# A change to a kernel

A Trainium2 kernel in Tile. Each change is traced through the code before it is run; then its result is given, and at the end why.

## The inputs

From the reference program:

~~~python
D_MODEL = 1024
BATCH = 1
SEQ = 256
DEPTH = 2
GRID_W = 64
CTX_LEN = 256
N_EVEN = (DEPTH + 1) // 2
N_ODD = DEPTH // 2
EPS = 1e-6
ROPE_BASE = 10000.0
CHUNK = 128
Q_BLOCK = 128
RET_HEADS = 8
RET_DK = 64
RET_DV = 64
RET_WIDTH = RET_HEADS * RET_DV
SSD_HEADS = 8
SSD_HEADDIM = 64
SSD_INNER = SSD_HEADS * SSD_HEADDIM
SSD_GROUPS = 2
SSD_STATE = 128
SSD_CONV = 5
CONV_CH = SSD_INNER + 2 * SSD_GROUPS * SSD_STATE
IN0_SPLITS = [RET_WIDTH, 2 * RET_WIDTH, 3 * RET_WIDTH, 4 * RET_WIDTH, 4 * RET_WIDTH + SSD_INNER, 4 * RET_WIDTH + SSD_INNER + CONV_CH]
IN0_WIDTH = 4 * RET_WIDTH + SSD_INNER + CONV_CH + 2 * SSD_HEADS
MIX0_WIDTH = RET_WIDTH + SSD_INNER
MLA_HEADS = 16
QK_NOPE = 64
QK_ROPE = 32
V_HEAD = 64
KV_RANK = 256
Q_RANK = 768
IN1_WIDTH = Q_RANK + KV_RANK + QK_ROPE
MLA_WIDTH = MLA_HEADS * V_HEAD
_FF_CEIL = -(-8 * D_MODEL // 3)
D_FF = -(-_FF_CEIL // 256) * 256
kernel_name = 'hybrid_retention_ssd_mla_prefix_dit'
~~~

The reference program's inputs, by name, type and shape:

~~~text
x: float32 [1, 256, 1024]
c: float32 [1, 1024]
ctx: float32 [1, 256, 1024]
c_ctx: float32 [1024]
w_ada: float32 [2, 1024, 6144]
b_ada: float32 [2, 6144]
w_ffn_gate: float32 [2, 1024, 2816]
w_ffn_up: float32 [2, 1024, 2816]
w_ffn_down: float32 [2, 2816, 1024]
ret_ssd_w_in: float32 [1, 1024, 3600]
ssd_conv_w: float32 [1, 5, 1024]
ssd_conv_b: float32 [1, 1024]
ssd_dt_bias: float32 [1, 2, 8]
ssd_a_log: float32 [1, 2, 8]
ssd_d: float32 [1, 8]
ssd_norm_w: float32 [1, 512]
ret_decay_logit: float32 [1, 2, 8]
ret_gn_w: float32 [1, 512]
ret_ssd_w_out: float32 [1, 1024, 1024]
mla_w_in: float32 [1, 1024, 1056]
mla_q_norm_w: float32 [1, 768]
mla_w_uq: float32 [1, 768, 1536]
mla_kv_norm_w: float32 [1, 256]
mla_w_ukv: float32 [1, 256, 2048]
mla_w_out: float32 [1, 1024, 1024]
final_norm_w: float32 [1024]
~~~

## The kernel

This version passes the check below. Parts that the changes do not touch are left out, as marked.

~~~python
from contextlib import ExitStack
from collections import deque
import numpy as np
import concourse.bass as bass
import concourse.tile as tile
from concourse import mybir
from concourse._compat import with_exitstack
F32 = mybir.dt.float32
F32R = mybir.dt.float32r
I32 = mybir.dt.int32
AF = mybir.ActivationFunctionType
ALU = mybir.AluOpType
AX = mybir.AxisListType
PSUM = bass.MemoryType.PSUM
EPS = 1e-6
NHEAP = 75
LA = 4
LD = 2
PVD = 1
F1 = 3
AS = 1
F2 = 6
MS = {mybir.EngineType.PE}
NRAW = 4
CTX = (0, 256)
LAT = (256, 512)
PC, PBA, PCW, PCB, PGN, PSN, PD, PDT, PAL, PDL, PQN, PKN, PFN = 0, 16, 112, 152, 160, 164, 168, 172, 188, 204, 220, 226, 228
PID, PS2, PS8 = 236, 364, 366
NPRM = 374
CPM, CPR, CEB, CLO = 0, 128, 256, 258
NCST = 386
MAGIC = 0x5F3759DF
class Feed:
    def __init__(self, nc, rawp, tile):
        self.nc, self.rawp, self.tile = nc, rawp, tile
        self.loads, self.units = [], []
        self.raw, self.parts = {}, {}
        self.nl = self.ns = self.nu = 0
        self.last = {}
    def add(self, ap, parts):
        li, c = len(self.loads), 0
        self.loads.append((ap, sum(parts)))
        for n in parts:
            self.last[li] = len(self.units)
            self.units.append((li, c, n))
            c += n
    def load_to(self, li):
        while self.nl <= min(li, len(self.loads) - 1):
            ap, n = self.loads[self.nl]
            t = self.rawp.tile([128, 2112], F32, tag="raw", name="raw")
            self.nc.sync.dma_start(out=t[:, 0:n], in_=ap)
            self.raw[self.nl] = t
            self.nl += 1
    def split_to(self, u, eng=None):
        while self.ns <= min(u, len(self.units) - 1):
# ... lines 56 to 58 left out
            hi, lo = self.tile("wh", F32R), self.tile("wl", F32R)
# ... lines 60 to 66 left out
    def get(self, la):
        u = self.nu
        self.nu += 1
        self.split_to(u + la)
        return self.parts.pop(u)
@with_exitstack
def hybrid_kernel(ctx, tc, xin, prm_in, cst_in, ph_in, wad0, wadr, wad, wv, win0, win, wo0, wgu, wdn, wi1, wukv, wuq, wo1, out, dbg=None):
    nc = tc.nc
    PE, DVE, ACT, POOL = nc.tensor, nc.vector, nc.scalar, nc.gpsimd
    dbg = dbg or {}
    CSE, GSE = DVE, DVE
    cpool = ctx.enter_context(tc.tile_pool(name="cpool", bufs=1))
    small = ctx.enter_context(tc.tile_pool(name="small", bufs=24))
    rawp = ctx.enter_context(tc.tile_pool(name="rawp", bufs=NRAW))
    heap = ctx.enter_context(tc.tile_pool(name="heap", bufs=NHEAP))
    dram = ctx.enter_context(tc.tile_pool(name="dram", bufs=1, space=bass.MemoryType.DRAM))
    psp = ctx.enter_context(tc.tile_pool(name="psp", bufs=8, space=PSUM))
    def T(nm, dt=F32):
        return heap.tile([128, 528], dt, tag="t", name=nm)[:, 0:512]
    def B(nm):
        return psp.tile([128, 512], F32, tag="b", name=nm)
    def S(nm, n=96, dt=F32):
        return small.tile([128, 96], dt, tag="s", name=nm)[:, 0:n]
    def dump(name, src, rows=128):
        if name in dbg:
            nc.sync.dma_start(out=dbg[name], in_=src)
    prm = cpool.tile([128, NPRM], F32, tag="prm", name="prm")
    cst = cpool.tile([128, NCST], F32, tag="cst", name="cst")
    ones = cpool.tile([128, 128], F32, tag="ones", name="ones")
    ident = prm[:, PID:PID + 128]
    feed = Feed(nc, rawp, lambda nm, dt: heap.tile([128, 528], dt, tag="t", name=nm))
# ... lines 98 to 106 left out
    def add_ffn(i):
        for half in range(2):
            for m in range(11):
                feed.add(wgu[i, half * 11 + m], K8 * 2)
            for m in range(8):
                feed.add(wdn[i, half * 8 + m], [512, 512, 384])
# ... lines 113 to 122 left out
    add_ffn(1)
    def split(x, nm, cols=(0, 512)):
        c0, c1 = cols
        hi, lo = T(nm + "h", F32R), T(nm + "l", F32R)
        ACT.copy(hi[:, c0:c1], x[:, c0:c1])
        DVE.tensor_tensor(lo[:, c0:c1], x[:, c0:c1], hi[:, c0:c1].bitcast(F32), op=ALU.subtract)
        return hi, lo
    def mm3(ps, wh, wl, xh, xl, first, last):
        PE.matmul(ps, wh, xh, start=first, stop=False)
        PE.matmul(ps, wh, xl, start=False, stop=False)
        PE.matmul(ps, wl, xh, start=False, stop=last)
    def gemm(x, nk, cols=(0, 512)):
        c0, c1 = cols
        ps = B("g")
        for k in range(nk):
            if k % 4 == 0:
                wh, wl = feed.get(LA)
            xh, xl = x[k]
            w = slice((k % 4) * 128, (k % 4 + 1) * 128)
            mm3(ps[:, c0:c1], wh[:, w], wl[:, w], xh[:, c0:c1], xl[:, c0:c1], k == 0, k == nk - 1)
        return ps
    def gemm_group(x, nk, n_t, cols=(0, 512), on_k=None):
        cols = cols if isinstance(cols, list) else [cols] * n_t
        w = [[feed.get(0) for _ in range((nk + 3) // 4)] for _ in range(n_t)]
        pss = [B("g") for _ in range(n_t)]
        for k in range(nk):
            if on_k:
                on_k(k)
            if k == nk - 1:
                feed.split_to(feed.nu - 1 + LA)
            xh, xl = x[k]
            s = slice((k % 4) * 128, (k % 4 + 1) * 128)
            for n, ps in enumerate(pss):
                c0, c1 = cols[n]
                wh, wl = w[n][k // 4]
                mm3(ps[:, c0:c1], wh[:, s], wl[:, s], xh[:, c0:c1], xl[:, c0:c1], k == 0, k == nk - 1)
        return pss
    def rsqrt(x, n):
        i = S("ri", n, I32)
        DVE.tensor_scalar(out=i, in0=x.bitcast(I32), scalar1=1, scalar2=None, op0=ALU.logical_shift_right)
        r = S("rj", n, I32)
        DVE.tensor_scalar(out=r, in0=i, scalar1=-1, scalar2=MAGIC, op0=ALU.mult, op1=ALU.add)
        r = r.bitcast(F32)
        for a, b, c in ((0.5, None, -1.5), (0.375 ** 0.5, -1.25 / 0.375 ** 0.5, 1.875)):
            t, r2 = S("rt", n), S("rr", n)
            DVE.scalar_tensor_tensor(out=t, in0=r, scalar=a if b else -a, in1=r, op0=ALU.mult, op1=ALU.mult)
            DVE.tensor_tensor(t, t, x, op=ALU.mult)
            if b:
                DVE.scalar_tensor_tensor(out=t, in0=t, scalar=b, in1=t, op0=ALU.add, op1=ALU.mult)
            DVE.scalar_tensor_tensor(out=r2, in0=t, scalar=abs(c), in1=r, op0=ALU.add, op1=ALU.mult)
            r = r2
        return r
    def softplus(x, n):
        na, e, d, s, z, t, m = (S("sp%d" % i, n) for i in range(7))
        DVE.scalar_tensor_tensor(out=na, in0=x, scalar=-1.0, in1=x, op0=ALU.mult, op1=ALU.min)
        ACT.activation(e, na, AF.Exp)
        DVE.tensor_scalar(out=d, in0=e, scalar1=2.0, scalar2=None, op0=ALU.add)
        DVE.reciprocal(d, d)
        DVE.tensor_tensor(s, e, d, op=ALU.mult)
        DVE.tensor_tensor(z, s, s, op=ALU.mult)
        DVE.tensor_scalar(out=t, in0=z, scalar1=1.0 / 15, scalar2=None, op0=ALU.mult)
        for c in (13, 11, 9, 7, 5, 3):
            DVE.scalar_tensor_tensor(out=t, in0=t, scalar=1.0 / c, in1=z, op0=ALU.add, op1=ALU.mult)
        DVE.scalar_tensor_tensor(out=t, in0=t, scalar=1.0, in1=s, op0=ALU.add, op1=ALU.mult)
        DVE.tensor_scalar(out=m, in0=x, scalar1=0.0, scalar2=None, op0=ALU.max)
        r = S("spr", n)
        DVE.scalar_tensor_tensor(out=r, in0=t, scalar=2.0, in1=m, op0=ALU.mult, op1=ALU.add)
        return r
    def bcast_rows(r, nch):
        ps = B("rb")
        for c in range(nch):
            PE.matmul(ps[:, c * 128:(c + 1) * 128], r[:, c:c + 1].to_broadcast([128, 128]), ident, start=True, stop=True)
        return ps
    def rstd(sumsqs, chunks, n):
        ps = B("st")
        nch = len(chunks)
        ms = None
        for i, q in enumerate(sumsqs):
            o = i * nch
            for j, c in enumerate(chunks):
                PE.matmul(ps[:, o + j:o + j + 1], q[:, c * 128:(c + 1) * 128], ones[:, 0:1], start=True, stop=True)
            m = S("ms", nch)
            if ms is None:
                DVE.tensor_scalar(out=m, in0=ps[:, o:o + nch], scalar1=1.0 / n, scalar2=EPS, op0=ALU.mult, op1=ALU.add)
            else:
                DVE.scalar_tensor_tensor(out=m, in0=ps[:, o:o + nch], scalar=1.0 / n, in1=ms, op0=ALU.mult, op1=ALU.add)
            ms = m
        return bcast_rows(rsqrt(ms, nch), nch)
    class SumSq:
        def __init__(self, cols):
            self.cols, self.acc = cols, []
        def add(self, x, last=False):
            c0, c1 = self.cols
            q = T("sq")
            ACT.activation(q[:, c0:c1], x[:, c0:c1], AF.Square)
            if last or not self.acc:
                self.acc.append(q)
            else:
                POOL.tensor_tensor(self.acc[0][:, c0:c1], self.acc[0][:, c0:c1], q[:, c0:c1], op=ALU.add)
    mod = [cpool.tile([128, 48, 2], F32, tag="mod%d" % l, name="mod%d" % l) for l in range(2)]
    badj = cpool.tile([128, 2, 48], F32, tag="badj", name="badj")
    csil = cpool.tile([128, 8, 32], F32, tag="csil", name="csil")
    piece_in, piece_ps = {}, {}
    def piece_load(k):
        piece_in[k] = [T("pc") for _ in range(4)]
        for g in range(4):
            nc.sync.dma_start(out=piece_in[k][g], in_=wad0[k, g])
    def piece_mm(k):
        t = piece_in.pop(k)
        ps = piece_ps[k] = B("ad")
        for i in range(2):
            for g in range(4):
                PE.matmul(ps[32 * g:32 * g + 32, 0:256], csil[:, 2 * g + i, :], t[g][:, i * 256:i * 256 + 256], start=(i == 0), stop=(i == 1), tile_position=(0, 32 * g))
    def piece_sel(k):
        ev = T("adev")
        ACT.copy(ev[:, 0:256], piece_ps.pop(k)[:, 0:256])
        p2 = B("ad2")
        for b in range(2):
            PE.matmul(p2[:, 2 * b:2 * b + 2], ev[:, b * 128:(b + 1) * 128], prm[:, PS2:PS2 + 2], start=True, stop=True)
        m = mod[0][:, 0:16, :].rearrange("p (s k) r -> p s k r", s=2)[:, :, k, :]
        bb = badj[:, 0, 0:16].rearrange("p (s k) -> p s k", s=2)[:, :, k:k + 1]
        DVE.tensor_tensor(m, p2[:, 0:4].rearrange("p (s r) -> p s r", s=2), bb.to_broadcast([128, 2, 2]), op=ALU.add)
# ... lines 245 to 247 left out
    def ada_load(n=1):
        for _ in range(n):
# ... lines 250 to 252 left out
            if i < 16 or i >= 32:
                r = rawp.tile([128, 2112], F32, tag="raw", name="ar")
# ... lines 255 to 264 left out
        ps = B("ad")
# ... lines 266 to 288 left out
    def ada_all():
        for i in range(5):
            yield from ada_gen(i)
            ada_done[0] = i + 1
    ada_it = ada_all()
    def ada_step(n=1):
        for _ in range(n):
            next(ada_it, None)
    def ada_until(i):
        while ada_done[0] < i:
            if next(ada_it, "end") == "end":
                break
    def modulate(h, rb, l, shift, scale, parts, x):
        c0, c1 = parts[0][0], parts[-1][1]
        def on_k(k):
            u, a, hi, lo = T("nu"), T("na"), T("xh", F32R), T("xl", F32R)
            DVE.tensor_tensor(u[:, c0:c1], h[k][:, c0:c1], rb[:, 0:c1 - c0], op=ALU.mult)
            for p, q, r in parts:
                sc, sh = mod[l][:, scale * 8 + k, r:r + 1], mod[l][:, shift * 8 + k, r:r + 1]
                ACT.activation(hi[:, p:q], u[:, p:q], AF.Identity, bias=sh, scale=sc)
                DVE.tensor_scalar(out=a[:, p:q], in0=u[:, p:q], scalar1=sc, scalar2=sh, op0=ALU.mult, op1=ALU.add)
            DVE.tensor_tensor(lo[:, c0:c1], a[:, c0:c1], hi[:, c0:c1].bitcast(F32), op=ALU.subtract)
            x.append((hi, lo))
        return on_k
    BOTH = [(0, 256, 1), (256, 512, 0)]
    LATP = [(256, 512, 0)]
# ... lines 315 to 325 left out
    cc = prm[:, PC:PC + 16]
    th = S("th", 16)
    ACT.activation(th, cc, AF.Tanh, scale=0.5)
    DVE.tensor_scalar(out=th, in0=th, scalar1=0.5, scalar2=0.5, op0=ALU.mult, op1=ALU.add)
# ... lines 330 to 332 left out
        DVE.tensor_scalar(out=badj[:, :, o:o + 8], in0=badj[:, :, o:o + 8], scalar1=1.0, scalar2=None, op0=ALU.add)
    with tc.manual_schedule(engines=MS):
        sps = [B("st") for _ in range(4)]
        acc = [None, None]
        NS = 2
# ... lines 338 to 353 left out
        ms = S("ms", 4)
# ... lines 355 to 360 left out
        rb = bcast_rows(r, 4)
        piece_sel(0)
        rs = T("rs")
        ACT.copy(rs, rb)
        DVE.tensor_tensor(h[0], h[0], rb, op=ALU.mult)
        rb = None
        for k in range(1, 8):
            POOL.tensor_tensor(h[k], h[k], rs, op=ALU.mult)
    x0 = []
    def on_k(k):
        a, hi, lo = T("na"), T("xh", F32R), T("xl", F32R)
        for p, q, r in BOTH:
            sc, sh = mod[0][:, 8 + k, r:r + 1], mod[0][:, k, r:r + 1]
            ACT.activation(hi[:, p:q], h[k][:, p:q], AF.Identity, bias=sh, scale=sc)
            DVE.tensor_scalar(out=a[:, p:q], in0=h[k][:, p:q], scalar1=sc, scalar2=sh, op0=ALU.mult, op1=ALU.add)
        DVE.tensor_tensor(lo, a, hi.bitcast(F32), op=ALU.subtract)
        x0.append((hi, lo))
    gps = [B("g") for _ in range(6)]
    def group_mm(k):
        xh, xl = x0[k]
        w = [feed.get(2) for _ in range(2)]
        for n, ps in enumerate(gps):
            wh, wl = w[n // 3]
            sl = slice((n % 3) * 128, (n % 3 + 1) * 128)
            mm3(ps, wh[:, sl], wl[:, sl], xh, xl, k == 0, k == 7)
# ... lines 386 to 409 left out
    la_r = cpool.tile([128, 16], F32, tag="lar", name="la_r")
    nd = S("nd", 16)
    DVE.tensor_scalar(out=nd, in0=prm[:, PDL:PDL + 16], scalar1=-1.0, scalar2=None, op0=ALU.mult)
    spd = softplus(nd, 16)
    DVE.tensor_scalar(out=la_r, in0=spd, scalar1=-1.0, scalar2=None, op0=ALU.mult)
    na = cpool.tile([128, 16], F32, tag="na", name="na")
    ACT.activation(na, prm[:, PAL:PAL + 16], AF.Exp)
    DVE.tensor_scalar(out=na, in0=na, scalar1=-1.0, scalar2=None, op0=ALU.mult)
    def silu(u, eng):
        t = T("th")
        ACT.activation(t, u, AF.Tanh)
        if eng is DVE:
            DVE.scalar_tensor_tensor(out=u, in0=t, scalar=1.0, in1=u, op0=ALU.add, op1=ALU.mult)
        else:
            ACT.activation(t, t, AF.Copy, bias=1.0)
            eng.tensor_tensor(u, u, t, op=ALU.mult)
    chalf = cpool.tile([128, 48], F32, tag="chalf", name="chalf")
    DVE.tensor_scalar(out=chalf, in0=prm[:, PCW:PCW + 48], scalar1=0.5, scalar2=None, op0=ALU.mult)
    def conv(m, src, eng=None):
        eng = eng or DVE
        acc = T("cv")
        w = lambda d: chalf[:, 5 * m + d:5 * m + d + 1]
        ACT.activation(acc, src, AF.Identity, bias=chalf[:, 40 + m:41 + m], scale=w(2))
        a3 = acc.rearrange("p (s t) -> p s t", s=2)
        p3 = src.rearrange("p (s t) -> p s t", s=2)
        for d in (0, 1, 3, 4):
            o = d - 2
            lo, hi = max(0, -o), 256 - max(0, o)
            eng.scalar_tensor_tensor(out=a3[:, :, lo:hi], in0=p3[:, :, lo + o:hi + o], scalar=w(d), in1=a3[:, :, lo:hi], op0=ALU.mult, op1=ALU.add)
        return acc
    vc = [T("vc") for _ in range(4)]
    dtr = S("dtr", 64).rearrange("p (c n) -> p c n", c=4)
    wvp = [feed.get(0) for _ in range(8)]
    xbc = []
    for c in range(4):
# ... lines 445 to 457 left out
        for hf in range(2):
# ... lines 459 to 463 left out
            DVE.tensor_tensor(vc[c][:, hf * 256:(hf + 1) * 256].rearrange("p (n d) -> p n d", n=4), v3,
                              sm.unsqueeze(2).to_broadcast([128, 4, 64]), op=ALU.add)
            DVE.tensor_tensor(dtr[:, c, hf * 8:hf * 8 + 8], ps[:, 256:264], prm[:, PDT + hf * 8:PDT + hf * 8 + 8], op=ALU.add)
    wvp = vps = ps = None
    for c in range(4):
        dump("vc%d" % c, vc[c])
    dump("x0h", x0[0][0].bitcast(F32))
    tri = T("tri")
    nc.sync.dma_start(out=tri, in_=ph_in[0])
    rop = T("rop")
    nc.sync.dma_start(out=rop, in_=ph_in[1])
    efc, ebc = T("ef"), T("eb")
    nc.sync.dma_start(out=efc, in_=ph_in[2])
    nc.sync.dma_start(out=ebc, in_=ph_in[3])
    spt = softplus(dtr.rearrange("p c n -> p (c n)"), 64)
    dt = cpool.tile([128, 4, 16], F32, tag="dt", name="dt")
    DVE.tensor_copy(dt, spt.rearrange("p (c n) -> p c n", c=4))
    la = cpool.tile([128, 4, 16], F32, tag="la", name="la")
    DVE.tensor_tensor(la, dt, na.unsqueeze(1).to_broadcast([128, 4, 16]), op=ALU.mult)
    ddt = cpool.tile([128, 4, 8], F32, tag="ddt", name="ddt")
    DVE.tensor_tensor(ddt, dt[:, :, 0:8], dt[:, :, 8:16], op=ALU.subtract)
    cum = cpool.tile([128, 4, 16], F32, tag="cum", name="cum")
    tot = cpool.tile([128, 4, 16], F32, tag="tot", name="tot")
    wj = cpool.tile([128, 4, 16], F32, tag="wj", name="wj")
    etot = cpool.tile([128, 4, 16], F32, tag="etot", name="etot")
    cumd = dram.tile([24, 512], F32, tag="cumd", name="cumd")
    wfar = cpool.tile([128, 16], F32, tag="wfar", name="wfar")
# ... lines 491 to 508 left out
        DVE.tensor_scalar(out=cx[0:8, 128:256], in0=cumr[0:8, 384:512], scalar1=cumr[0:8, 383:384], scalar2=None, op0=ALU.add)
        DVE.tensor_scalar(out=cx[32:40, 256:384], in0=cumr[32:40, 256:384], scalar1=cumr[32:40, 384:385], scalar2=None, op0=ALU.add)
# ... lines 511 to 514 left out
        DVE.tensor_tensor(wj, tot, cum, op=ALU.subtract)
        ACT.activation(wj, wj, AF.Exp)
        DVE.tensor_tensor(wj, wj, dt, op=ALU.mult)
# ... lines 518 to 538 left out
    xst = []
    def xs_transpose():
        for c in range(4):
            ps = B("tp")
            for m in range(4):
                PE.transpose(ps[:, m * 128:(m + 1) * 128], xbc[m][:, c * 128:(c + 1) * 128], ident)
            t = T("xst")
            ACT.copy(t, ps)
            xst.append(t)
            yield
    yssd = []
    xm = [None] * 8
    raw = {}
    ysp = [None]
    def ssd_scores(g):
        bm, cm = xbc[4 + g], xbc[6 + g]
        res = []
        for parts in (((0, 0, 512),), ((1, 0, 512),), ((2, 256, 512), (3, 256, 512))):
            ps = B("sc")
            o = 0
            for j, i0, i1 in parts:
                PE.matmul(ps[:, o:o + i1 - i0], bm[:, j * 128:(j + 1) * 128], cm[:, i0:i1], start=True, stop=True)
                o += i1 - i0
            t = T("sc")
            ACT.copy(t, ps)
            res.append(t)
        xbc[4 + g] = xbc[6 + g] = None
        return res
    bcs = {}
    def bc_load(hd):
        for d in range(3):
            bcs[hd, d] = T("bc")
            nc.sync.dma_start(out=bcs[hd, d], in_=cumd[8 * d + hd:8 * d + hd + 1, :].to_broadcast([128, 512]))
    def ssd_mask(hd, sc):
        if hd < 7:
            bc_load(hd + 1)
        u = [bcs.pop((hd, d)) for d in range(3)]
        M, sel = T("M"), T("sel")
        v4 = lambda t: t.rearrange("p (c i) -> p c i", c=4)
        v22 = lambda t: t.rearrange("p (a b i) -> p a b i", a=2, b=2)
        POOL.tensor_tensor(v4(M), v4(u[0]), cum[:, :, hd:hd + 1].to_broadcast([128, 4, 128]), op=ALU.subtract)
        for c in range(4):
            cc = slice(c * 128, (c + 1) * 128)
            DVE.scalar_tensor_tensor(out=M[:, cc], in0=u[1][:, cc], scalar=cum[:, c, 8 + hd:9 + hd], in1=M[:, cc], op0=ALU.subtract, op1=ALU.min)
            POOL.tensor_scalar(out=sel[:, cc], in0=cst[:, CLO:CLO + 128], scalar1=ddt[:, c, hd:hd + 1], scalar2=dt[:, c, 8 + hd:9 + hd], op0=ALU.mult, op1=ALU.add)
        ACT.activation(M, M, AF.Exp)
        DVE.tensor_tensor(M, M, sel, op=ALU.mult)
        two = sel
        ACT.activation(u[2], u[2], AF.Exp)
        ACT.activation(v22(u[0])[:, :, 1, :], v22(u[0])[:, :, 1, :], AF.Exp)
        ACT.activation(v22(u[1])[:, :, 0, :], v22(u[1])[:, :, 0, :], AF.Exp)
        far = ((wfar[:, hd:hd + 1], wj[:, 0, 8 + hd:9 + hd]), (wj[:, 1, hd:hd + 1], wfar[:, 8 + hd:9 + hd]))
        blk = lambda t, c: t[:, c * 128:(c + 1) * 128]
        am = [T("am") for _ in range(3)]
        a = [am[0], am[1], am[2][:, 0:256], am[2][:, 256:512]]
        for j in range(2):
            i = 1 - j
            DVE.tensor_tensor(blk(a[j], j), blk(sc[j], j), blk(M, j), op=ALU.mult)
            DVE.scalar_tensor_tensor(out=blk(a[j], i), in0=blk(sc[j], i), scalar=wj[:, j, 8 * j + hd:8 * j + hd + 1], in1=blk(u[j], i), op0=ALU.mult, op1=ALU.mult)
            tw = two[:, 256 * j:256 * j + 256]
            POOL.tensor_scalar(out=tw, in0=u[2][:, 0:256], scalar1=far[j][0], scalar2=None, op0=ALU.mult)
            DVE.scalar_tensor_tensor(out=tw, in0=u[2][:, 256:512], scalar=far[j][1], in1=tw, op0=ALU.mult, op1=ALU.add)
            DVE.tensor_tensor(a[j][:, 256:512], sc[j][:, 256:512], tw, op=ALU.mult)
        for j in (2, 3):
            i = 5 - j
            o, oi, d = (j - 2) * 128, (i - 2) * 128, j - 2
            s2 = sc[2][:, d * 256:(d + 1) * 256]
            DVE.tensor_tensor(a[j][:, o:o + 128], s2[:, o:o + 128], blk(M, j), op=ALU.mult)
            DVE.scalar_tensor_tensor(out=a[j][:, oi:oi + 128], in0=s2[:, oi:oi + 128], scalar=wj[:, j, 8 * d + hd:8 * d + hd + 1], in1=blk(u[d], i), op0=ALU.mult, op1=ALU.mult)
        return a
    def pv(ps, hds, v, a):
        for j in range(4):
            i0 = 0 if j < 2 else 256
            for n, hd in enumerate(hds):
                PE.matmul(ps[64 * n:64 * n + 64, i0:512], v[j][:, hd * 64:hd * 64 + 64], a[n][j],
                          start=(j == 0), stop=(j == 3), tile_position=(0, 64 * n))
    def ssd_gen():
        bc_load(0)
        sc = ssd_scores(0)
        yield
        yield from xs_transpose()
        a = {}
        def heads(p):
            ps = B("ys")
            pv(ps, (2 * p, 2 * p + 1), xst, (a.pop(2 * p), a.pop(2 * p + 1)))
            y = xbc[p]
            DVE.scalar_tensor_tensor(out=y, in0=xbc[p], scalar=prm[:, PD + p:PD + p + 1], in1=ps, op0=ALU.mult, op1=ALU.add)
            yssd.append(y)
        for hd in range(8):
            if hd == 4:
                sc = ssd_scores(1)
            a[hd] = ssd_mask(hd, sc)
            yield
            if hd % 2 == PVD % 2 and hd >= PVD:
                heads(len(yssd))
                yield
        for p in range(len(yssd), 4):
            heads(p)
            yield
    def rope(ps, scale):
        t = T("qk")
        ACT.activation(t, ps, AF.Copy, scale=scale)
        return t
    def rope2(t):
        tl = t[:, 256:512]
        ps = B("pm")
        PE.matmul(ps[:, 0:256], cst[:, CPR:CPR + 128], tl, start=True, stop=True)
        r = T("rt")
        DVE.tensor_tensor(r[:, 0:256], ps[:, 0:256], rop[:, 256:512], op=ALU.mult)
        POOL.tensor_tensor(tl, tl, rop[:, 0:256], op=ALU.mult)
        DVE.tensor_tensor(tl, tl, r[:, 0:256], op=ALU.add)
    H2 = (slice(0, 64), slice(64, 128))
    def lay(p):
        t = raw.pop(("k", p))
        ks = [T("ks", F32R) for _ in range(2)]
        for n in range(2):
            a, b = H2[n], H2[1 - n]
            ACT.copy(ks[n][a, :], t[a, :])
            DVE.tensor_tensor(ks[n][b, :], t[a, :], ks[n][a, :].bitcast(F32), op=ALU.subtract)
        t = raw.pop(("q", p))
        qd = [T("qd", F32R) for _ in range(2)]
        ql = T("ql", F32R)
        for n in range(2):
            a, b = H2[n], H2[1 - n]
            ACT.copy(qd[n][a, :], t[a, :])
            POOL.tensor_copy(qd[n][b, :], t[a, :])
            DVE.tensor_tensor(ql[a, :], t[a, :], qd[n][a, :].bitcast(F32), op=ALU.subtract)
        return ks, qd, ql
    yret = {}
    def ret_masks(hd):
        f, b = T("mf"), T("mb")
        ACT.activation(f, efc, AF.Exp, scale=la_r[:, hd:hd + 1])
        ACT.activation(b, ebc, AF.Exp, scale=la_r[:, 8 + hd:9 + hd])
        POOL.affine_select(out=f[:, 0:128], in_=f[:, 0:128], compare_op=ALU.is_ge, fill=0.0, base=0, pattern=[[1, 128]], channel_multiplier=-1)
        POOL.affine_select(out=b[:, 128:256], in_=b[:, 128:256], compare_op=ALU.is_gt, fill=0.0, base=0, pattern=[[-1, 128]], channel_multiplier=1)
        f2 = f.rearrange("p (a b i) -> p a b i", a=2, b=2)
        b2 = b.rearrange("p (a b i) -> p a b i", a=2, b=2)
        POOL.tensor_tensor(f2[:, :, 0, :], f2[:, :, 0, :], b2[:, :, 1, :], op=ALU.add)
        POOL.tensor_tensor(f[:, 384:512], f[:, 384:512], b[:, 0:128], op=ALU.add)
        POOL.tensor_tensor(b[:, 256:384], b[:, 256:384], f[:, 128:256], op=ALU.add)
        POOL.tensor_copy(b2[:, :, 1, :], f2[:, :, 0, :])
        return f, b
    def ret_gen():
        for p in range(4):
            mk = [ret_masks(2 * p), ret_masks(2 * p + 1)]
            yield
            while ("k", p) not in raw:
                yield
            ks, qd, ql = lay(p)
            yield
            yps = B("yr")
            def scores(j):
                i0 = 0 if j < 2 else 256
                w = 512 - i0
                am = []
                for n in range(2):
                    ps = B("rs")
                    s = slice(j * 128, (j + 1) * 128)
                    PE.matmul(ps[:, 0:w], ks[n][:, s], qd[n][:, i0:512], start=True, stop=False)
                    PE.matmul(ps[:, 0:w], ks[n][H2[n], s], ql[H2[n], i0:512], start=False, stop=True)
                    f, b = mk[n]
                    a = T("ra")
                    DVE.tensor_tensor(a[:, 0:w], ps[:, 0:w], (f, b, f, b)[j][:, 0:w], op=ALU.mult)
                    am.append(a)
                return am
            am = scores(0)
            for j in range(4):
                i0 = 0 if j < 2 else 256
                w = 512 - i0
                nx = scores(j + 1) if j < 3 else None
                for n in range(2):
                    hd = 2 * p + n
                    PE.matmul(yps[H2[n], i0:512], vc[j][:, hd * 64:hd * 64 + 64], am[n][:, 0:w], start=(j == 0), stop=(j == 3), tile_position=(0, 64 * n))
                am = nx
                yield
            y, q = T("yr"), T("yq")
            ACT.copy(y, yps)
            ACT.activation(q, yps, AF.Square)
            ks = qd = ql = mk = yps = None
            yield
            ps = B("gn")
            for c in range(4):
                PE.matmul(ps[:, 2 * c:2 * c + 2], q[:, c * 128:(c + 1) * 128], cst[:, CEB:CEB + 2], start=True, stop=True)
            ms = S("ms", 8)
            DVE.tensor_scalar(out=ms, in0=ps[:, 0:8], scalar1=1.0 / 64, scalar2=EPS, op0=ALU.mult, op1=ALU.add)
            r = rsqrt(ms, 8)
            re = T("re")
            DVE.tensor_copy(re.rearrange("p (n d) -> p n d", n=8), r.unsqueeze(2).to_broadcast([128, 8, 64]))
            q = ps = None
            yield
            rb = B("rb")
            for c in range(4):
                PE.matmul(rb[:, c * 128:(c + 1) * 128], re[:, c * 128:(c + 1) * 128], ident, start=True, stop=True)
            DVE.scalar_tensor_tensor(out=y, in0=y, scalar=prm[:, PGN + p:PGN + p + 1], in1=rb, op0=ALU.mult, op1=ALU.mult)
            re = rb = None
            yret[p] = y
            yield
    side = deque([ssd_gen(), ret_gen()])
    def fill(n):
        while n > 0 and side:
            try:
                next(side[0])
                n -= 1
            except StopIteration:
                side.popleft()
    def gate():
        ps = gemm(x0, 8)
        t = T("zg")
        ACT.activation(t, ps, AF.Copy, scale=0.5)
        silu(t, GSE)
        return t
    for p in range(4):
        for key, scale in (("q", 1.0), ("k", 0.125)):
            t = rope(gemm(x0, 8), scale)
            fill(F1)
            rope2(t)
            raw[key, p] = t
            ada_step(AS)
    rop = t = None
    sss = SumSq((0, 512))
    zg = {}
    def gated():
        for p in list(zg):
            if p in yret:
                y = yret.pop(p)
                DVE.tensor_tensor(y, y, zg.pop(p), op=ALU.mult)
                xm[4 + p] = split(y, "m")
    for m in range(8):
        t = gate()
        if m < 4:
            while len(yssd) <= m:
                fill(1)
            y = yssd[m]
            DVE.tensor_tensor(y, y, t, op=ALU.mult)
            sss.add(y, last=(m == 3))
        else:
            zg[m - 4] = t
        if m == 3:
            rs = rstd(sss.acc, [0, 1, 2, 3], 512)
            for p in range(4):
                DVE.scalar_tensor_tensor(out=yssd[p], in0=yssd[p], scalar=prm[:, PSN + p:PSN + p + 1], in1=rs, op0=ALU.mult, op1=ALU.mult)
                xm[p] = split(yssd[p], "m")
            rs = yssd = sss = None
        t = None
        fill(F2)
        gated()
        ada_step(2 - AS)
    fill(1000)
    gated()
    x0 = vc = xst = xbc = zg = yret = None
    efc = ebc = None
    ada_until(1)
    h = []
    for k in range(8):
        t = T("h")
        nc.sync.dma_start(out=t, in_=xin[k])
        h.append(t)
    def residual(k, ps, l, gate, parts):
        for a, b, r in parts:
            DVE.scalar_tensor_tensor(out=h[k][:, a:b], in0=ps[:, a:b], scalar=mod[l][:, gate * 8 + k, r:r + 1], in1=h[k][:, a:b], op0=ALU.mult, op1=ALU.add)
    def project(x, l, gate, parts, tick=lambda: None):
        cols = (parts[0][0], parts[-1][1])
        ss = SumSq(cols)
        k = 0
        pss = gemm_group(x, 8, 4, cols)
        for k in range(8):
            ps = pss[k] if k < 4 else gemm(x, 8, cols)
            residual(k, ps, l, gate, parts)
            ss.add(h[k], last=(k == 7))
            tick()
        return ss
    def ffn(l, ss, parts, started=lambda: None, tick=lambda: None):
        cols = (parts[0][0], parts[-1][1])
        c0, c1 = cols
        chunks = list(range(c0 // 128, c1 // 128))
        rb = rstd(ss.acc, chunks, 1024)
        x = []
        on_k = modulate(h, rb, l, 3, 4, parts, x)
        so = SumSq(cols)
        for half in range(2):
            hid = []
            pre = None
            for m in range(11):
                if half == 0 and m < 2:
                    if m == 0:
                        pre = gemm_group(x, 8, 4, cols, on_k=on_k)
                    pg, pu = pre[2 * m], pre[2 * m + 1]
                else:
                    pre = None
                    pg = gemm(x, 8, cols)
                    pu = gemm(x, 8, cols)
                sg = T("sg")
                ACT.activation(sg[:, c0:c1], pg[:, c0:c1], AF.Silu)
                DVE.tensor_tensor(sg[:, c0:c1], sg[:, c0:c1], pu[:, c0:c1], op=ALU.mult)
                hid.append(split(sg, "hd", cols))
                if half == 0 and m == 1:
                    started()
            if half == 1:
                x = None
            for k in range(8):
                ps = gemm(hid, 11, cols)
                residual(k, ps, l, 5, parts)
                if half == 1:
                    so.add(h[k], last=(k == 7))
                if half == 1:
                    tick()
            hid = None
        return so
    ss = project(xm, 0, 2, BOTH, tick=ada_load)
    xm = None
    dump("h1", h[1])
    ada_until(2)
    ss = ffn(0, ss, BOTH, started=lambda: ada_until(3), tick=ada_load)
    dump("h2", h[1])
    rb = rstd(ss.acc, [0, 1, 2, 3], 1024)
    x1 = []
    on_k = modulate(h, rb, 1, 0, 1, BOTH, x1)
# ... lines 856 to 858 left out
    pss = gemm_group(x1, 8, 7, cols=[(0, 512)] * 3 + [LAT] * 4, on_k=on_k)
# ... lines 860 to 869 left out
    def rope_mla(t, o):
        ps = B("pm")
        tl = t[:, o:o + 256]
        PE.matmul(ps[:, 0:256], cst[:, CPM:CPM + 128], tl, start=True, stop=True)
        r = T("rr")
        DVE.tensor_tensor(r[:, 0:256], ps[:, 0:256], mS, op=ALU.mult)
        DVE.tensor_tensor(tl, tl, mC, op=ALU.mult)
        DVE.tensor_tensor(tl, tl, r[:, 0:256], op=ALU.add)
# ... lines 878 to 882 left out
        ps = pss[3 + m] if m < 4 else gemm(x1, 8, LAT)
        t = T("cq")
        ACT.copy(t[:, 256:512], ps[:, 256:512])
        ssq.add(ps, last=(m == 5))
# ... lines 887 to 895 left out
    SC = float(96.0 ** -0.5)
# ... lines 897 to 900 left out
    def dmar(o, i):
        nc.sync.dma_start(out=o.bitcast(F32), in_=i.bitcast(F32))
    def place_k(p, ps):
        for n in range(2):
            kH[2 * p + n], kL[2 * p + n] = T("kH", F32R), T("kL", F32R)
            hi, lo, s = kH[2 * p + n], kL[2 * p + n], ps[H2[n], :]
            ACT.copy(hi[0:64, :], s)
            DVE.tensor_tensor(lo[0:64, :], s, hi[0:64, :].bitcast(F32), op=ALU.subtract)
            dmar(hi[64:96, :], kpeh[0:32, :])
            dmar(lo[64:96, :], kpel[0:32, :])
    def place_v(c, u, ps):
        v = T("va")
        ACT.copy(v, ps)
        va[c, u] = v
    def place_q(p, ps):
        qH[p], qL[p] = T("qH", F32R), T("qL", F32R)
        for n in range(2):
            o = slice(256 * n, 256 * n + 256)
            s = ps[H2[n], 256:512]
            ACT.copy(qH[p][0:64, o], s)
            DVE.tensor_tensor(qL[p][0:64, o], s, qH[p][0:64, o].bitcast(F32), op=ALU.subtract)
            g = (2 * p + n) % 4
            dmar(qH[p][64:96, o], qpe[p // 2][0][32 * g:32 * g + 32, 0:256])
            dmar(qL[p][64:96, o], qpe[p // 2][1][32 * g:32 * g + 32, 0:256])
# ... lines 925 to 961 left out
    def scores(hd):
        p, o = hd // 2, (hd % 2) * 256
        P = []
# ... lines 965 to 977 left out
    def turn(P, pt):
        for qt in range(2):
            ps = B("tp")
            for c in range(4):
                PE.transpose(ps[:, c * 128:(c + 1) * 128], P[qt][:, c * 128:(c + 1) * 128], ident)
            o = pt.rearrange("p (c q) -> p c q", c=4)[:, :, qt * 128:(qt + 1) * 128]
            (ACT.copy if qt == 0 else DVE.tensor_copy)(o, ps.rearrange("p (c q) -> p c q", c=4))
    def attend(p, pt):
        ps = B("ya")
        for c in range(4):
            for n in range(2):
                hd = 2 * p + n
                PE.matmul(ps[H2[n], 0:256], va[c, hd // 8][:, (hd % 8) * 64:(hd % 8) * 64 + 64], pt[:, n * 1024 + c * 256:n * 1024 + c * 256 + 256],
                          start=(c == 0), stop=(c == 3), tile_position=(0, 64 * n))
        hi, lo = T("oh", F32R), T("ol", F32R)
        ACT.copy(hi[:, 256:512], ps[:, 0:256])
        DVE.tensor_tensor(lo[:, 256:512], ps[:, 0:256], hi[:, 256:512].bitcast(F32), op=ALU.subtract)
        xo.append((hi, lo))
    def attention():
        Ps, pts = {}, {}
        for hd in range(18):
# ... lines 999 to 1005 left out
            if hd >= 2:
                p = (hd - 2) // 2
                if hd % 2 == 0:
                    pts[p] = rawp.tile([128, 2112], F32, tag="raw", name="pt")
# ... lines 1010 to 1015 left out
    for _ in half_steps(0):
# ... lines 1017 to 1022 left out
    for _ in half_steps(1):
# ... lines 1024 to 1027 left out
    for _ in att:
# ... lines 1029 to 1031 left out
    ss = project(xo, 1, 2, LATP)
    xo = None
    dump("h3", h[1][:, 256:512])
    ss = ffn(1, ss, LATP)
    dump("h4", h[1][:, 256:512])
    rb = rstd(ss.acc, [2, 3], 1024)
    for k in range(8):
        o = T("o")
        DVE.scalar_tensor_tensor(out=o[:, 0:256], in0=h[k][:, 256:512], scalar=prm[:, PFN + k:PFN + k + 1], in1=rb[:, 0:256], op0=ALU.mult, op1=ALU.mult)
        (nc.sync if k % 2 == 0 else nc.scalar).dma_start(out=out[k], in_=o[:, 0:256])
def _consts():
    f = np.float32
    p = np.arange(128)
    cst = np.zeros((128, NCST), f)
# ... lines 1046 to 1066 left out
    def tables(rot):
        t = np.arange(256)
        row, col = (t // 64).astype(f), (t % 64).astype(f)
        n = rot // 4
        inv = np.power(f(10000.0), -np.arange(n, dtype=f) / f(n)).astype(f)
        ang = np.concatenate([row[:, None] * inv, col[:, None] * inv], -1).astype(f)
        return np.cos(ang).T, np.sin(ang).T
    c, s = tables(64)
    ph[1, :, 0:256] = np.tile(c, (4, 1))
    ph[1, :, 256:512] = np.tile(np.concatenate([-s, s]), (2, 1))
    c, s = tables(32)
    ph[4, :, 0:256] = np.tile(np.concatenate([c, c]), (4, 1))
    ph[4, :, 256:512] = np.tile(np.concatenate([-s, s]), (4, 1))
    return pc, cst, ph
def _layout(inp):
# ... lines 1082 to 1085 left out
    cols = lambda v: v.reshape(-1, 128).T
    rows = lambda v: np.broadcast_to(v.reshape(1, -1), (128, v.size))
    cc = np.stack([cols(g["c"][0]), cols(g["c_ctx"])], -1).reshape(128, 16)
# ... lines 1089 to 1099 left out
    a["wad"] = np.stack([wa[1][:, s * 2048:(s + 1) * 2048].reshape(8, 128, 4, 512).transpose(0, 2, 1, 3) for s in range(2)])
    def tiles(w, nk, n_per):
        m = w.shape[1] // 128
        t = w.reshape(nk, 128, m, 128).transpose(2, 1, 0, 3).reshape(m, 128, nk * 128)
        return t.reshape(m // n_per, n_per, 128, nk * 128).transpose(0, 2, 1, 3).reshape(m // n_per, 128, n_per * nk * 128)
# ... lines 1105 to 1121 left out
    t = tiles(np.concatenate([w[:, 768:1024], np.tile(w[:, 1024:1056], (1, 4)), w[:, 0:768], w[:, 0:128]], 1), 8, 2)
# ... lines 1123 to 1131 left out
_ORDER = ["xin", "prm", "cst", "ph", "wad0", "wadr", "wad", "wv", "win0", "win", "wo0", "wgu", "wdn", "wi1", "wukv", "wuq", "wo1"]
def kernel(**inputs):
# ... lines 1134 to 1138 left out
    for name in _ORDER:
        a = np.ascontiguousarray(laid[name])
        arrays[f"in_{name}_dram"] = a
        args.append(nc.dram_tensor(f"in_{name}_dram", a.shape, mybir.dt.from_np(a.dtype), kind="ExternalInput").ap())
    out = nc.dram_tensor("out_0_dram", (8, 128, 256), F32, kind="ExternalOutput").ap()
# ... lines 1144 to 1149 left out
~~~

## The check

Each version is built for the chip and then run in the instruction-level simulator with its race detector on. The run must end, and the outputs must be finite and agree with the reference within bounds. A version can fail by a data race, a semaphore race, a deadlock, NaN or inf, wrong values, a read of memory that it has not written, or a refusal by the build. The simulator fills memory that was never written with NaN and refuses most reads of bytes that still belong to an earlier tile. Tile gives a tile its slot at its first write; tiles of one tag take their slots in the order in which the code first writes them, while other ready work may be reordered; a deadlock over slots is found when the kernel is built.

## Change 1, to the kernel above

~~~diff
--- before.py
+++ after.py
@@ -16,10 +16,13 @@
 NHEAP = 75
 LA = 4
 LD = 2
-PVD = 1
+PVD = 2
 F1 = 3
-AS = 1
-F2 = 6
+FA, RK = (1, 3, 5, 7), 3
+RS = 1
+ADA, ADB, FB = (2,), (2,), (1, 3, 4, 5, 7)
+NGP = 5
+F2 = 4
 MS = {mybir.EngineType.PE}
 NRAW = 4
 CTX = (0, 256)
@@ -74,7 +77,7 @@
     nc = tc.nc
     PE, DVE, ACT, POOL = nc.tensor, nc.vector, nc.scalar, nc.gpsimd
     dbg = dbg or {}
-    CSE, GSE = DVE, DVE
+    CSE, GSE, MSE, AFE = DVE, DVE, POOL, DVE
     cpool = ctx.enter_context(tc.tile_pool(name="cpool", bufs=1))
     small = ctx.enter_context(tc.tile_pool(name="small", bufs=24))
     rawp = ctx.enter_context(tc.tile_pool(name="rawp", bufs=NRAW))
@@ -131,7 +134,7 @@
         PE.matmul(ps, wh, xh, start=first, stop=False)
         PE.matmul(ps, wh, xl, start=False, stop=False)
         PE.matmul(ps, wl, xh, start=False, stop=last)
-    def gemm(x, nk, cols=(0, 512)):
+    def gemm(x, nk, cols=(0, 512), mid=None):
         c0, c1 = cols
         ps = B("g")
         for k in range(nk):
@@ -140,6 +143,8 @@
             xh, xl = x[k]
             w = slice((k % 4) * 128, (k % 4 + 1) * 128)
             mm3(ps[:, c0:c1], wh[:, w], wl[:, w], xh[:, c0:c1], xl[:, c0:c1], k == 0, k == nk - 1)
+            if mid:
+                mid(k)
         return ps
     def gemm_group(x, nk, n_t, cols=(0, 512), on_k=None):
         cols = cols if isinstance(cols, list) else [cols] * n_t
@@ -193,7 +198,7 @@
         for c in range(nch):
             PE.matmul(ps[:, c * 128:(c + 1) * 128], r[:, c:c + 1].to_broadcast([128, 128]), ident, start=True, stop=True)
         return ps
-    def rstd(sumsqs, chunks, n):
+    def rstd_r(sumsqs, chunks, n):
         ps = B("st")
         nch = len(chunks)
         ms = None
@@ -207,7 +212,9 @@
             else:
                 DVE.scalar_tensor_tensor(out=m, in0=ps[:, o:o + nch], scalar=1.0 / n, in1=ms, op0=ALU.mult, op1=ALU.add)
             ms = m
-        return bcast_rows(rsqrt(ms, nch), nch)
+        return rsqrt(ms, nch)
+    def rstd(sumsqs, chunks, n):
+        return bcast_rows(rstd_r(sumsqs, chunks, n), len(chunks))
     class SumSq:
         def __init__(self, cols):
             self.cols, self.acc = cols, []
@@ -470,11 +477,6 @@
     dump("x0h", x0[0][0].bitcast(F32))
     tri = T("tri")
     nc.sync.dma_start(out=tri, in_=ph_in[0])
-    rop = T("rop")
-    nc.sync.dma_start(out=rop, in_=ph_in[1])
-    efc, ebc = T("ef"), T("eb")
-    nc.sync.dma_start(out=efc, in_=ph_in[2])
-    nc.sync.dma_start(out=ebc, in_=ph_in[3])
     spt = softplus(dtr.rearrange("p c n -> p (c n)"), 64)
     dt = cpool.tile([128, 4, 16], F32, tag="dt", name="dt")
     DVE.tensor_copy(dt, spt.rearrange("p (c n) -> p c n", c=4))
@@ -548,7 +550,7 @@
             yield
     yssd = []
     xm = [None] * 8
-    raw = {}
+    zg, yret = {}, {}
     ysp = [None]
     def ssd_scores(g):
         bm, cm = xbc[4 + g], xbc[6 + g]
@@ -569,7 +571,7 @@
         for d in range(3):
             bcs[hd, d] = T("bc")
             nc.sync.dma_start(out=bcs[hd, d], in_=cumd[8 * d + hd:8 * d + hd + 1, :].to_broadcast([128, 512]))
-    def ssd_mask(hd, sc):
+    def ssd_exps(hd):
         if hd < 7:
             bc_load(hd + 1)
         u = [bcs.pop((hd, d)) for d in range(3)]
@@ -580,38 +582,40 @@
         for c in range(4):
             cc = slice(c * 128, (c + 1) * 128)
             DVE.scalar_tensor_tensor(out=M[:, cc], in0=u[1][:, cc], scalar=cum[:, c, 8 + hd:9 + hd], in1=M[:, cc], op0=ALU.subtract, op1=ALU.min)
-            POOL.tensor_scalar(out=sel[:, cc], in0=cst[:, CLO:CLO + 128], scalar1=ddt[:, c, hd:hd + 1], scalar2=dt[:, c, 8 + hd:9 + hd], op0=ALU.mult, op1=ALU.add)
+            ACT.activation(sel[:, cc], cst[:, CLO:CLO + 128], AF.Identity, bias=dt[:, c, 8 + hd:9 + hd], scale=ddt[:, c, hd:hd + 1])
         ACT.activation(M, M, AF.Exp)
-        DVE.tensor_tensor(M, M, sel, op=ALU.mult)
-        two = sel
         ACT.activation(u[2], u[2], AF.Exp)
         ACT.activation(v22(u[0])[:, :, 1, :], v22(u[0])[:, :, 1, :], AF.Exp)
         ACT.activation(v22(u[1])[:, :, 0, :], v22(u[1])[:, :, 0, :], AF.Exp)
+        return u, M, sel
+    def ssd_mask(hd, sc, u, M, sel):
+        MSE.tensor_tensor(M, M, sel, op=ALU.mult)
+        two = sel
         far = ((wfar[:, hd:hd + 1], wj[:, 0, 8 + hd:9 + hd]), (wj[:, 1, hd:hd + 1], wfar[:, 8 + hd:9 + hd]))
         blk = lambda t, c: t[:, c * 128:(c + 1) * 128]
-        am = [T("am") for _ in range(3)]
-        a = [am[0], am[1], am[2][:, 0:256], am[2][:, 256:512]]
+        a0 = T("a0")
+        w = lambda d, j: wj[:, j, 8 * d + hd:8 * d + hd + 1]
+        DVE.tensor_tensor(blk(a0, 0), blk(sc[0], 0), blk(M, 0), op=ALU.mult)
+        DVE.tensor_tensor(blk(M, 1), blk(sc[1], 1), blk(M, 1), op=ALU.mult)
+        m2 = M.rearrange("p (c i) -> p c i", c=4)[:, 2:4]
+        DVE.tensor_tensor(m2, sc[2].rearrange("p (c i) -> p c i", c=4)[:, 0:4:3], m2, op=ALU.mult)
+        DVE.scalar_tensor_tensor(out=blk(a0, 1), in0=blk(sc[0], 1), scalar=w(0, 0), in1=blk(u[0], 1), op0=ALU.mult, op1=ALU.mult)
+        DVE.scalar_tensor_tensor(out=blk(u[1], 0), in0=blk(sc[1], 0), scalar=w(1, 1), in1=blk(u[1], 0), op0=ALU.mult, op1=ALU.mult)
+        DVE.scalar_tensor_tensor(out=blk(u[0], 3), in0=blk(sc[2], 1), scalar=w(0, 2), in1=blk(u[0], 3), op0=ALU.mult, op1=ALU.mult)
+        DVE.scalar_tensor_tensor(out=blk(u[1], 2), in0=blk(sc[2], 2), scalar=w(1, 3), in1=blk(u[1], 2), op0=ALU.mult, op1=ALU.mult)
         for j in range(2):
-            i = 1 - j
-            DVE.tensor_tensor(blk(a[j], j), blk(sc[j], j), blk(M, j), op=ALU.mult)
-            DVE.scalar_tensor_tensor(out=blk(a[j], i), in0=blk(sc[j], i), scalar=wj[:, j, 8 * j + hd:8 * j + hd + 1], in1=blk(u[j], i), op0=ALU.mult, op1=ALU.mult)
             tw = two[:, 256 * j:256 * j + 256]
-            POOL.tensor_scalar(out=tw, in0=u[2][:, 0:256], scalar1=far[j][0], scalar2=None, op0=ALU.mult)
+            ACT.activation(tw, u[2][:, 0:256], AF.Copy, scale=far[j][0])
             DVE.scalar_tensor_tensor(out=tw, in0=u[2][:, 256:512], scalar=far[j][1], in1=tw, op0=ALU.mult, op1=ALU.add)
-            DVE.tensor_tensor(a[j][:, 256:512], sc[j][:, 256:512], tw, op=ALU.mult)
-        for j in (2, 3):
-            i = 5 - j
-            o, oi, d = (j - 2) * 128, (i - 2) * 128, j - 2
-            s2 = sc[2][:, d * 256:(d + 1) * 256]
-            DVE.tensor_tensor(a[j][:, o:o + 128], s2[:, o:o + 128], blk(M, j), op=ALU.mult)
-            DVE.scalar_tensor_tensor(out=a[j][:, oi:oi + 128], in0=s2[:, oi:oi + 128], scalar=wj[:, j, 8 * d + hd:8 * d + hd + 1], in1=blk(u[d], i), op0=ALU.mult, op1=ALU.mult)
-        return a
+            AFE.tensor_tensor(tw if j else a0[:, 256:512], sc[j][:, 256:512], tw, op=ALU.mult)
+        return ((0, 0, a0), (1, 128, blk(M, 1)), (1, 0, blk(u[1], 0)), (1, 256, two[:, 256:512]),
+                (2, 256, blk(M, 2)), (2, 384, blk(u[0], 3)), (3, 384, blk(M, 3)), (3, 256, blk(u[1], 2)))
     def pv(ps, hds, v, a):
-        for j in range(4):
-            i0 = 0 if j < 2 else 256
+        for q in range(8):
             for n, hd in enumerate(hds):
-                PE.matmul(ps[64 * n:64 * n + 64, i0:512], v[j][:, hd * 64:hd * 64 + 64], a[n][j],
-                          start=(j == 0), stop=(j == 3), tile_position=(0, 64 * n))
+                j, i0, m = a[n][q]
+                PE.matmul(ps[64 * n:64 * n + 64, i0:i0 + m.shape[1]], v[j][:, hd * 64:hd * 64 + 64], m,
+                          start=(q == 0), stop=(q == 7), tile_position=(0, 64 * n))
     def ssd_gen():
         bc_load(0)
         sc = ssd_scores(0)
@@ -624,10 +628,16 @@
             y = xbc[p]
             DVE.scalar_tensor_tensor(out=y, in0=xbc[p], scalar=prm[:, PD + p:PD + p + 1], in1=ps, op0=ALU.mult, op1=ALU.add)
             yssd.append(y)
+        nx = ssd_exps(0)
+        yield
         for hd in range(8):
             if hd == 4:
                 sc = ssd_scores(1)
-            a[hd] = ssd_mask(hd, sc)
+            ex = nx
+            if hd < 7:
+                nx = ssd_exps(hd + 1)
+                yield
+            a[hd] = ssd_mask(hd, sc, *ex)
             yield
             if hd % 2 == PVD % 2 and hd >= PVD:
                 heads(len(yssd))
@@ -635,6 +645,8 @@
         for p in range(len(yssd), 4):
             heads(p)
             yield
+        xst.clear()
+    raw = {}
     def rope(ps, scale):
         t = T("qk")
         ACT.activation(t, ps, AF.Copy, scale=scale)
@@ -661,10 +673,9 @@
         for n in range(2):
             a, b = H2[n], H2[1 - n]
             ACT.copy(qd[n][a, :], t[a, :])
-            POOL.tensor_copy(qd[n][b, :], t[a, :])
+            ACT.copy(qd[n][b, :], t[a, :])
             DVE.tensor_tensor(ql[a, :], t[a, :], qd[n][a, :].bitcast(F32), op=ALU.subtract)
         return ks, qd, ql
-    yret = {}
     def ret_masks(hd):
         f, b = T("mf"), T("mb")
         ACT.activation(f, efc, AF.Exp, scale=la_r[:, hd:hd + 1])
@@ -678,8 +689,8 @@
         POOL.tensor_tensor(b[:, 256:384], b[:, 256:384], f[:, 128:256], op=ALU.add)
         POOL.tensor_copy(b2[:, :, 1, :], f2[:, :, 0, :])
         return f, b
-    def ret_gen():
-        for p in range(4):
+    def ret_gen(p0, p1):
+        for p in range(p0, p1):
             mk = [ret_masks(2 * p), ret_masks(2 * p + 1)]
             yield
             while ("k", p) not in raw:
@@ -714,7 +725,7 @@
             y, q = T("yr"), T("yq")
             ACT.copy(y, yps)
             ACT.activation(q, yps, AF.Square)
-            ks = qd = ql = mk = yps = None
+            ks = qd = ql = mk = yps = am = nx = f = b = None
             yield
             ps = B("gn")
             for c in range(4):
@@ -730,10 +741,9 @@
             for c in range(4):
                 PE.matmul(rb[:, c * 128:(c + 1) * 128], re[:, c * 128:(c + 1) * 128], ident, start=True, stop=True)
             DVE.scalar_tensor_tensor(out=y, in0=y, scalar=prm[:, PGN + p:PGN + p + 1], in1=rb, op0=ALU.mult, op1=ALU.mult)
-            re = rb = None
             yret[p] = y
+            y = re = rb = None
             yield
-    side = deque([ssd_gen(), ret_gen()])
     def fill(n):
         while n > 0 and side:
             try:
@@ -741,22 +751,56 @@
                 n -= 1
             except StopIteration:
                 side.popleft()
+    todo, zs = [], []
+    def roped():
+        key, p, t = todo.pop()
+        rope2(t)
+        raw[key, p] = t
+    def midA(k):
+        if k in FA:
+            fill(1)
+        if k == RK and todo:
+            roped()
+        if k in ADA:
+            ada_step()
+    def midB(k):
+        if k in FB:
+            fill(1)
+        if k == RK and todo:
+            roped()
+        if k in ADB:
+            ada_step()
+    sss = SumSq((0, 512))
+    def ssd_fin():
+        while len(zs) < 4:
+            yield
+        for m in range(4):
+            DVE.tensor_tensor(yssd[m], yssd[m], zs[m], op=ALU.mult)
+            sss.add(yssd[m], last=(m == 3))
+            if m % 2:
+                yield
+        r = rstd_r(sss.acc, [0, 1, 2, 3], 512)
+        yield
+        rs = bcast_rows(r, 4)
+        for p in range(4):
+            DVE.scalar_tensor_tensor(out=yssd[p], in0=yssd[p], scalar=prm[:, PSN + p:PSN + p + 1], in1=rs, op0=ALU.mult, op1=ALU.mult)
+            xm[p] = split(yssd[p], "m")
+        yield
     def gate():
-        ps = gemm(x0, 8)
+        ps = gemm(x0, 8, mid=midB)
         t = T("zg")
         ACT.activation(t, ps, AF.Copy, scale=0.5)
         silu(t, GSE)
         return t
+    side = deque([ssd_gen(), ret_gen(0, RS), ssd_fin(), ret_gen(RS, 4)])
+    rop, efc, ebc = T("rop"), T("ef"), T("eb")
+    nc.sync.dma_start(out=rop, in_=ph_in[1])
     for p in range(4):
         for key, scale in (("q", 1.0), ("k", 0.125)):
-            t = rope(gemm(x0, 8), scale)
-            fill(F1)
-            rope2(t)
-            raw[key, p] = t
-            ada_step(AS)
-    rop = t = None
-    sss = SumSq((0, 512))
-    zg = {}
+            t = rope(gemm(x0, 8, mid=midA), scale)
+            todo.append((key, p, t))
+    nc.sync.dma_start(out=efc, in_=ph_in[2])
+    nc.sync.dma_start(out=ebc, in_=ph_in[3])
     def gated():
         for p in list(zg):
             if p in yret:
@@ -766,43 +810,27 @@
     for m in range(8):
         t = gate()
         if m < 4:
-            while len(yssd) <= m:
-                fill(1)
-            y = yssd[m]
-            DVE.tensor_tensor(y, y, t, op=ALU.mult)
-            sss.add(y, last=(m == 3))
+            zs.append(t)
         else:
             zg[m - 4] = t
-        if m == 3:
-            rs = rstd(sss.acc, [0, 1, 2, 3], 512)
-            for p in range(4):
-                DVE.scalar_tensor_tensor(out=yssd[p], in0=yssd[p], scalar=prm[:, PSN + p:PSN + p + 1], in1=rs, op0=ALU.mult, op1=ALU.mult)
-                xm[p] = split(yssd[p], "m")
-            rs = yssd = sss = None
-        t = None
-        fill(F2)
         gated()
-        ada_step(2 - AS)
-    fill(1000)
-    gated()
-    x0 = vc = xst = xbc = zg = yret = None
-    efc = ebc = None
-    ada_until(1)
+    x0 = t = None
     h = []
     for k in range(8):
         t = T("h")
         nc.sync.dma_start(out=t, in_=xin[k])
         h.append(t)
+    t = None
     def residual(k, ps, l, gate, parts):
         for a, b, r in parts:
             DVE.scalar_tensor_tensor(out=h[k][:, a:b], in0=ps[:, a:b], scalar=mod[l][:, gate * 8 + k, r:r + 1], in1=h[k][:, a:b], op0=ALU.mult, op1=ALU.add)
-    def project(x, l, gate, parts, tick=lambda: None):
+    def project(x, l, gate, parts, tick=lambda: None, NG=4, on_k=None):
         cols = (parts[0][0], parts[-1][1])
         ss = SumSq(cols)
         k = 0
-        pss = gemm_group(x, 8, 4, cols)
+        pss = gemm_group(x, 8, NG, cols, on_k=on_k)
         for k in range(8):
-            ps = pss[k] if k < 4 else gemm(x, 8, cols)
+            ps = pss[k] if k < NG else gemm(x, 8, cols)
             residual(k, ps, l, gate, parts)
             ss.add(h[k], last=(k == 7))
             tick()
@@ -844,8 +872,14 @@
                     tick()
             hid = None
         return so
-    ss = project(xm, 0, 2, BOTH, tick=ada_load)
-    xm = None
+    def tail(k):
+        if k == 3:
+            fill(1000)
+            gated()
+            ada_until(1)
+    ss = project(xm, 0, 2, BOTH, tick=ada_load, NG=NGP, on_k=tail)
+    xm = vc = xst = xbc = zg = yssd = None
+    efc = ebc = rop = None
     dump("h1", h[1])
     ada_until(2)
     ss = ffn(0, ss, BOTH, started=lambda: ada_until(3), tick=ada_load)
~~~

### Trace

1. The hunks, in order.
- Constants: `PVD` 1→2; `AS` removed; `FA, RK`, `RS = 1`, `ADA, ADB, FB`, `NGP = 5` added; `F2` 4.
- Engine aliases `MSE` (POOL) and `AFE` (DVE).
- `gemm` gains `mid(k)`, called while its PSUM tile is open.
- `rstd` is divided into `rstd_r` and `bcast_rows`.
- The tiles and loads of `rop`, `efc`, `ebc` are removed from their old place (heap tag "t").
- `zg, yret` are created earlier.
- `ssd_mask` is cut into `ssd_exps` and `ssd_mask`; results go into a0, M, u[0], u[1] and sel; `pv` uses eight pieces.
- `ssd_gen` has an extra stage and extra yields.
- `lay` moves a copy from POOL to ACT.
- `ret_gen(p0, p1)`; more names cleared.
- `todo`, `roped`, `midA`, `midB`, `ssd_fin`; `gate` uses `midB`; `side` has four generators.
- `rop`, `efc`, `ebc` are created before the q/k loop; `rop` is loaded there, `efc` and `ebc` after the loop.
- The z loop collects `zs`; `project` takes `NG` and `on_k`; `tail` drains `side` at k == 3.

2. `pv` and has_written. Does each column start with a clearing matmul? q = 0 is `(0, 0, a0)`, where a0 is 512 wide, with `start=(q == 0)`. It overwrites columns 0:512 of its 64 partitions, two whole quadrants. The Trainium skill's PSUM page says first_mm clears the bank over the written quadrants; n = 0 covers partitions 0-63 and n = 1 covers 64-127, so neither clears the other. Pieces 1-7 add onto set bits.

3. Are the eight pieces the old matrices?
- j = 0: block 0 is sc[0]·M, block 1 uses `w(0, 0)` = wj[:,0,hd], and 256:512 uses the far term. All of a0 is written.
- j = 1: M block 1 at 128, u[1] block 0 at 0 with wj[:,1,8+hd], and sel 256:512 at 256.
- j = 2: the old s2[:,0:128] is sc[2] block 0; the old s2[:,128:256] is block 1 times wj[:,2,hd]·u[0] block 3, at column 384.
- j = 3: sc[2] block 3 at 384, and block 2 times wj[:,3,8+hd]·u[1] block 2 at 256.

`[:, 0:4:3]` selects blocks 0 and 3. Every piece matches the old matrices.

4. Is sel overwritten before M uses it? `MSE.tensor_tensor(M, M, sel, op=ALU.mult)` is written before `ACT.activation(tw, ...)`; Tile tracks write-after-read between engines, so the ACT write waits. POOL touches only SBUF here. The new ACT operands are [128,1] scale and bias pointers, which the skill's ScalarE page permits.

5. How many steps has `ssd_gen` now? First yield: 1. `xs_transpose`: 4, total 5. After `nx = ssd_exps(0)`: 6. In the loop over hd, `if hd < 7` yields 7 times, total 13. The yield after `ssd_mask` adds 8, total 21. The heads branch needs hd even and hd >= 2, so hd = 2, 4, 6: 3 more, total 24. At hd = 2 it pops a[0] and a[1], which exist. Then `range(3, 4)` gives one more: 25. The next call clears xst and raises StopIteration.

6. How many fills run in the q/k loop? `midA` calls `fill(1)` at k = 1, 3, 5, 7, so 4 per gemm. The loop has 4 × 2 = 8 gemms: 32 fills. `side` is assigned just above this loop, so nothing drew from it earlier.
- gemm 1 (q, 0): fills 1-4, all inside `ssd_gen`.
- gemm 4 (k, 1): fills 13-16, still `ssd_gen`.
- gemm 6 ends with fill 24.
- gemm 7 (q, 3): k = 1 is fill 25, the last yield of `ssd_gen`. k = 3 is fill 26.

In fill 26 `next(side[0])` raises StopIteration; the handler is `side.popleft()` without reducing n, and the while repeats. Then `ret_gen(0, 1)` starts inside the same call.

7. What does that first step read? `mk = [ret_masks(2 * p), ret_masks(2 * p + 1)]`, and there `ACT.activation(f, efc, AF.Exp, scale=la_r[:, hd:hd + 1])` and the same with `ebc`. Who has written efc by then? The old `nc.sync.dma_start(out=efc, in_=ph_in[2])` near `tri` is deleted. The new one stands after the `for p in range(4)` loop, so it is traced after gemm 8. Before the loop only `rop, efc, ebc = T("rop"), T("ef"), T("eb")` runs, and that writes nothing. At gemm 7, k = 3, the tiles behind efc and ebc have had no write, and under the stated rule no slot.

8. Could the scheduler put the load ahead of the read? Dependencies follow the traced order. The later DMA is a write after a read and must wait for the ACT reads. No edge makes the reads wait for the load, so reordering cannot help.

9. Could the steps before it run slower? A fill is one yield, and no `ssd_gen` yield sits in a waiting loop, so 25 is exact. Fills 26-32 are seven steps of `ret_gen(0, 1)`. Its guard `while ("k", p) not in raw` comes after `ret_masks`, so it does not delay the read. The read occurs on every schedule.

10. `rop`: its DMA precedes the loop, and `roped` first runs in gemm 2 at k = 3. Written before read.

11. `todo`: each rope result is popped at k == 3 of the next gemm; the last, (k, 3), is popped in the first gate through `midB`. `ret_gen` for p = 3 finds both keys.

12. `ssd_fin` waits for four entries in `zs`; `tail` drains everything at k == 3, and `x[k]` for k = 4 is read only after `gated()` has set xm[4..7]. For k < 4, xm[0..3] depends on `ssd_fin` having run. After the q/k loop, 8 × 5 = 40 fills remain in the gates. Seven steps of p = 0 were spent already; the few left and the short `ssd_fin` fit in 40. PSUM in `tail`: five group tiles leave three banks. `yps` takes one and each `scores` reuses the others after DVE reads them; tight, but this comes later than the finding.

13. Heap slots: around hd = 4 three finished heads hold 15 tiles, the next exps 5, the next bc 3, beside x0 (16), vc, xbc, xst, sc, feed parts and raw. This approaches 75, but `ada_gen` and `split_to` are partly left out, so the total cannot be formed. A slot deadlock stays only possible.

14. Weighing: the rearranged SSD arithmetic and its PSUM groups are sound. The certain fault is the read of efc and ebc at fill 26 of 32, before their only writes. A heap shortage is possible, but nothing printed proves it. The forecast is a read of memory that was never written, met at the first `ret_masks`.

Verdict before the run: it reads memory that it has not written, or goes out of bounds (chance of passing: 4 in 100).

### Result

The version read memory that it had not written, or went out of bounds.

~~~text
RuntimeError: Attempt to read data for sbuf tensor ef_1232 (id: 246) accessed memory that's potentially conflicting with
  - xst_1299 (line 88, id: 260)
~~~

## Trying a fix

Step 7 found this fault. The message's read of `ef_1232` (id 246) is the `efc` read in `ret_masks`, before any load; `xst_1299` (id 260) is the conflicting tile. The repair must write both tables before that read, without holding their slots through SSD.

~~~diff
--- before.py
+++ after.py
@@ -691,4 +691,7 @@
         return f, b
     def ret_gen(p0, p1):
+        if p0 == 0:
+            nc.sync.dma_start(out=efc, in_=ph_in[2])
+            nc.sync.dma_start(out=ebc, in_=ph_in[3])
         for p in range(p0, p1):
             mk = [ret_masks(2 * p), ret_masks(2 * p + 1)]
@@ -800,6 +803,4 @@
             t = rope(gemm(x0, 8, mid=midA), scale)
             todo.append((key, p, t))
-    nc.sync.dma_start(out=efc, in_=ph_in[2])
-    nc.sync.dma_start(out=ebc, in_=ph_in[3])
     def gated():
         for p in list(zg):
~~~

Both loads are now traced when `ret_gen(0, 1)` first runs, directly before its masks, so every `efc` and `ebc` read waits for them. `ssd_gen` has ended by then, so its peak gains no tile. The remaining risk is the heap: in `tail`, `h`, ten weight pairs, `xm` and retention tiles are live together, and with `ada_gen` partly unprinted the total cannot be formed. A pass is somewhat more likely than a slot deadlock. Chance of passing: 62 in 100.

The patched version passed the check.

The pass confirms that loads traced at the start of `ret_gen(0, 1)` precede the reads in `ret_masks`; the slot deadlock that the forecast weighed did not occur. It does not prove a count of heap slots, and the patched version was not run on a chip. The patch cures the fault and adds no needless order. Loading both tables beside `rop`, before the loop, would also put the loads ahead of the reads, but it would hold two more heap slots through SSD; that was not run.

## Why change 1 failed

The deciding rule, from the task's check and the code's order, is that a tile owns its bytes only from its first write, and `T("ef")` writes nothing; a DMA traced later cannot feed an earlier read. Before the change, both tables were loaded near `tri`, ahead of every fill. A chip would be harmed too: by the code, the masks would come from bytes that are not the tables.

The trace in hindsight. Steps 5 to 8 decided it, and they hold. A recount adds one figure to them: a retention pair has 9 yields, and 7 of the first pair's are spent in the q/k loop. The run also settles the slot doubts of step 13 (heap) and step 12 (PSUM) for the failing version: a deadlock over slots is found when the kernel is built, and that version reached the simulator's refused read. The patched version keeps `NGP = 5`, `RS = 1`, `FA` and 75 heap slots and passes, so neither doubt stops it either.

To carry over. When a load is moved past a loop that advances generators through a callback, count the yields against the calls and check that no generator reaches a read of the tile before the load is traced.
